# A change to a kernel

A Trainium2 kernel in Tile. Each change is traced through the code before it is run; then its result is given, and at the end why.

## The inputs

From the reference program:

~~~python
D_MODEL = 1024
BATCH = 1
SEQ = 512
DEPTH = 1
DEC_BATCH = 8
DEC_SEQ = 4
PAST_LEN = 256
PAGE_SIZE = 128
D_CONV = 512
CONV_WIDTH = 3
N_HEADS = 8
HEAD_DIM = 64
D_ATTN = N_HEADS * HEAD_DIM
Q_BLOCK = 128
N_GROUPS = 4
EXPERTS_PER_GROUP = 4
N_EXPERTS = N_GROUPS * EXPERTS_PER_GROUP
TOP_K = 2
D_EXPERT = 512
LN_EPS = 1e-5
DEEPNORM_ALPHA = (2 * DEPTH) ** 0.25
DEEPNORM_BETA = (8 * DEPTH) ** -0.25
N_IN = 3 * D_CONV + 3 * D_ATTN + N_HEADS + 2 * D_MODEL
SPLIT_POINTS = (D_CONV, 2 * D_CONV, 3 * D_CONV,
                3 * D_CONV + D_ATTN, 3 * D_CONV + 2 * D_ATTN, 3 * D_CONV + 3 * D_ATTN,
                3 * D_CONV + 3 * D_ATTN + N_HEADS, 3 * D_CONV + 3 * D_ATTN + N_HEADS + D_MODEL)
kernel_name = 'hybrid_conv_fox_hmoe_decode_step'
_drawn_inputs = setup_inputs
def setup_inputs(seed: int = 0) -> dict:
    key = jax.random.key(seed)
    ks = jax.random.split(key, 24)
    n_pages = PAST_LEN // PAGE_SIZE
    n_used = DEC_BATCH * n_pages
    n_pool = n_used + (n_used + 3) // 4
    f32 = jnp.float32
    nrm = lambda k, shape, s: jax.random.normal(k, shape, f32) * s
    page_table = jax.random.permutation(ks[0], n_pool)[:n_used].reshape(DEC_BATCH, n_pages).astype(jnp.int32)
    return {
        'x_prompt': nrm(ks[1], (BATCH, SEQ, D_MODEL), 1.0),
        'x_sample': nrm(ks[2], (DEC_BATCH, DEC_SEQ, D_MODEL), 1.0),
        'cache_k': nrm(ks[3], (DEPTH, n_pool, PAGE_SIZE, N_HEADS, HEAD_DIM), 1.0),
        'cache_v': nrm(ks[4], (DEPTH, n_pool, PAGE_SIZE, N_HEADS, HEAD_DIM), 1.0),
        'cache_logf': jax.nn.log_sigmoid(3.0 + nrm(ks[5], (DEPTH, n_pool, PAGE_SIZE, N_HEADS), 1.0)),
        'state_conv': nrm(ks[6], (DEPTH, DEC_BATCH, CONV_WIDTH - 1, D_CONV), 0.5),
        'page_table': page_table,
        'w_in': nrm(ks[7], (DEPTH, D_MODEL, N_IN), D_MODEL ** -0.5),
        'b_f': 3.0 + nrm(ks[8], (DEPTH, N_HEADS), 0.5),
        'conv_w': nrm(ks[9], (DEPTH, CONV_WIDTH, D_CONV), 0.5),
        'w_conv_out': nrm(ks[10], (DEPTH, D_CONV, D_MODEL), D_CONV ** -0.5),
        'w_attn_out': nrm(ks[11], (DEPTH, D_ATTN, D_MODEL), D_ATTN ** -0.5),
        'w_o': nrm(ks[12], (DEPTH, D_MODEL, D_MODEL), DEEPNORM_BETA * D_MODEL ** -0.5),
        'ln1_g': 1.0 + nrm(ks[13], (DEPTH, D_MODEL), 0.05),
        'ln1_b': nrm(ks[14], (DEPTH, D_MODEL), 0.02),
        'w_group': nrm(ks[15], (DEPTH, D_MODEL, N_GROUPS), D_MODEL ** -0.5),
        'w_router': nrm(ks[16], (DEPTH, D_MODEL, N_EXPERTS), D_MODEL ** -0.5),
        'w1': nrm(ks[17], (DEPTH, N_EXPERTS, D_MODEL, D_EXPERT), D_MODEL ** -0.5),
        'w3': nrm(ks[18], (DEPTH, N_EXPERTS, D_MODEL, D_EXPERT), D_MODEL ** -0.5),
        'w2': nrm(ks[19], (DEPTH, N_EXPERTS, D_EXPERT, D_MODEL), DEEPNORM_BETA * D_EXPERT ** -0.5),
        'ln2_g': 1.0 + nrm(ks[20], (DEPTH, D_MODEL), 0.05),
        'ln2_b': nrm(ks[21], (DEPTH, D_MODEL), 0.02),
    }
def setup_inputs(seed=0):
    import zlib
    import numpy as np
    out = dict(_drawn_inputs(seed))
    spreads = {}
    factors = {'cache_logf': 4.753, 'ln2_b': 2.755}
    for name, (base, spread) in spreads.items():
        noise = np.random.default_rng([zlib.crc32(name.encode()), seed]).standard_normal(out[name].shape)
        drawn = base * np.exp(spread * noise) if base else spread * noise
        out[name] = __import__('jax').numpy.asarray(drawn.astype(out[name].dtype))
    for name, factor in factors.items():
        out[name] = (out[name] * factor).astype(out[name].dtype)
    return out
~~~

## The kernel

This version passes the check below. Parts that the changes do not touch are left out, as marked.

~~~python
from contextlib import ExitStack
import concourse.bass as bass
import concourse.tile as tile
from concourse import mybir
from concourse._compat import with_exitstack
from concourse.masks import make_identity
import concourse._compat as _compat
def _quiet(msg, *args, **kwargs):
    kwargs.pop("level", None)
_compat.warn_once_per_call_stack = _quiet
_compat.log.warn_once_per_call_stack = _quiet
F32 = mybir.dt.float32
F32R = mybir.dt.float32r
BF = mybir.dt.bfloat16
F16 = mybir.dt.float16
I32 = mybir.dt.int32
AF = mybir.ActivationFunctionType
ALU = mybir.AluOpType
AX = mybir.AxisListType.X
PSUM = bass.MemoryType.PSUM
D = 1024
NPR = 512
NSM = 32
T = NPR + NSM
HT = T // 2
NT = 5
NH = 8
HD = 64
PG = 128
NE = 16
NG = 4
EG = 4
NR = NG + NE
DE = 512
EPS = 1e-5
ALPHA = 2.0 ** 0.25
CAP = 96
BIG = 1.0e30
FAR = 1024.0
NRB = 2
NPRE = 6
UN0 = 2
SB = 3
NE0 = 2
TAIL = """add20 add01 mean0- add11 add21 mean1- mean2- square0- inverse0- square1- square2- gain1- copy30 inverse1- gain2-
# ... lines 46 to 48 left out
WB = 4
KC = 2
ORDER = (4, 0, 1, 2, 3)
RING = ["pre"] * NPRE + ["rawb"] * NRB + ["raw"] * 2 + ["whl"] * 4 + ["half"] * 6
LAG = 2
MID = 4
FIRST = (1, 2, 3, 0, 4)
WARM = 8
DIRECT = (0, 2)
LNP = (1, 3)
ZJOB = 2
WK = (6, 4, 7, 5, 3, 16, 3)
XF = 3
VCUT = (0, 2, 5, 8)
RV = (0,)
QK0 = 5
QK1 = 4
XW = 3
CW = 3
X1Q = "gggaa"
ZPE = (3, 4)
AHEAD = 5
THR0 = 20
YB = 2
NXG = 3
VW = 260
LATE = (20, 21)
ACTQ = (19,)
C_XC, C_BG, C_CG, C_Q, C_K, C_V, C_FG, C_GA, C_GB = 0, 512, 1024, 1536, 2048, 2560, 3072, 3080, 4104
@with_exitstack
def layer_kernel(ctx: ExitStack, tc: tile.TileContext, i_, o_):
    nc = tc.nc
    mm = nc.tensor.matmul
# ... lines 82 to 109 left out
    def rows_of(t):
        return 128 if t < 4 else NSM
# ... lines 112 to 114 left out
    const = ctx.enter_context(tc.tile_pool(name="const", bufs=1))
    base_p = ctx.enter_context(tc.tile_pool(name="basep", bufs=1))
    psum = ctx.enter_context(tc.tile_pool(name="psum", bufs=1, space=PSUM))
    ph1 = ExitStack()
    p1 = ph1.enter_context(tc.tile_pool(name="p1", bufs=1))
    pha = ExitStack()
    pa = pha.enter_context(tc.tile_pool(name="pa", bufs=1, side="right"))
    def half(name, shape, dt=F32):
        return base_p.tile(shape, dt, name=name, tag="half", bufs=6)
    def halves_of(name, shape, dt=F32):
        return [half(f"{name}{a}", shape, dt) for a in range(2)]
    def ps_mm(name):
        return psum.tile([128, 2, 512], F32, name=name, tag="mm", bufs=2)
    def ps_s(name):
        return psum.tile([128, 512], F32, name=name, tag="s", bufs=2)
    def ps_t(name):
        return psum.tile([128, 4, 128], F32, name=name, tag="t", bufs=1)
    def ps_o(name):
        return psum.tile([128, 4, 128], F32, name=name, tag="o", bufs=1)
    def ps_4(name):
        return ps_s(name).rearrange("p (a b) -> p a b", a=4)
    def split(src, shape, name, eng=None, rnd=None):
        both = base_p.tile([128, 2] + shape[1:], F32R, name=name + "s", tag="whl", bufs=WB)
        h, l = both[:, 0], both[:, 1]
        if rnd:
            rnd.tensor_copy(h, src)
        else:
            nc.scalar.activation(h, src, AF.Copy)
        (eng or nc.vector).tensor_sub(l, src, h.bitcast(F32))
        return h, l
    def mm3(out, ah, al, bh, bl, first, last):
        mm(out, al, bh, start=first, stop=False)
        mm(out, ah, bl, start=False, stop=False)
        return mm(out, ah, bh, start=False, stop=last)
    onesb = const.tile([128, 128], BF, name="onesb")
    nc.vector.memset(onesb, 1.0)
    def keep_warm(out, n):
        for a in range(n):
            mm(out, onesb, onesb.unsqueeze(1).to_broadcast([128, 4, 128]), start=True, stop=True)
    keep_warm(ps_s("wake"), WARM)
    ident = const.tile([128, 128], F32, name="ident")
    make_identity(nc, ident)
    def f8(name, dt=F32, shape=None):
        return p1.tile(shape or [128, 4, T], dt, name=name, tag="f8", bufs=5)
    def raw_tile(name, w=256):
        return base_p.tile([128, 8, w], F32, name=name, tag="raw", bufs=2)
    def raw_in(c0, name, w=256):
        r = raw_tile(name, w)
        raw_ins.append(nc.sync.dma_start(r, w_in[:, :, c0:c0 + w]))
        return r
    raw_ins = []
    xa = [f8(f"xa{a}", shape=[128, 2, D]) for a in range(3)]
    def x_in(t):
        n = rows_of(t)
        nc.sync.dma_start(xa[t // 2][:n, t % 2], x_p[t * 128:(t + 1) * 128, :] if t < 4 else x_s)
# ... lines 170 to 178 left out
    bfb = pa.tile([128, NH], F32, name="bfb")
    nc.gpsimd.dma_start(bfb, i_["b_f"].to_broadcast([128, NH]))
    cw = p1.tile([128, 3, 4], F32, name="cw")
    nc.gpsimd.dma_start(cw, i_["conv_w"].rearrange("l j (f p) -> p (l j) f", p=128),
                        allow_slow_non_contiguous=True)
    st_sb = p1.tile([16, 512], F32, name="st_sb", tag="stsb")
    nc.gpsimd.dma_start(st_sb, st_rows)
    ptb = pa.tile([128, 16], I32, name="ptb")
    nc.gpsimd.dma_start(ptb, ptab.rearrange("n j -> (n j)").unsqueeze(0).to_broadcast([128, 16]))
    pt16 = pa.tile([16, 1], I32, name="pt16")
    for j in range(2):
        nc.gpsimd.dma_start(pt16[8 * j:8 * j + 8, :], ptab[:, j:j + 1])
    wrr = const.tile([128, 8, NR], F32, name="wrr")
    nc.gpsimd.dma_start(wrr[:, :, :NG], w_g)
    nc.gpsimd.dma_start(wrr[:, :, NG:], w_r)
    gb = const.tile([128, 2, 8], F32, name="gb")
# ... lines 195 to 212 left out
    smp = pa.tile([128, 8, NSM], F32, name="smp")
    sel = const.tile([128, NSM], F32, name="sel")
    halves = [(0, slice(0, HT)), (1, slice(HT, T))]
    def sample_rows(name, smp, w_of, n, part):
        pm = ps_mm(name)
        for i in range(2):
            for c in range(4):
                k = 2 * c + i
                mm(pm[32 * c:32 * c + 32, 0, :n], smp[:, k], w_of(k), start=i == 0, stop=i == 1,
                   skip_group_check=True)
        nc.scalar.activation(part[:, :n], pm[:, 0, :n], AF.Copy)
        mm(pm[:NSM, 1, :n], sel, part[:, :n], start=True, stop=True)
        return pm[:NSM, 1, :n]
    v = pa.tile([128, NT, 512], F32, name="v")
    zf = pa.tile([128, NT, NH], F32, name="zf")
# ... lines 228 to 230 left out
    for un in range(2):
# ... lines 232 to 240 left out
        def w_of(k):
            i = max(i for i in range(3) if cuts[i] <= k)
            return hl[i][0][:, k - cuts[i]], hl[i][1][:, k - cuts[i]]
        for t in (range(NT) if un == 0 else (4, 0, 1, 2, 3)):
# ... lines 245 to 260 left out
            else:
                part = pa.tile([128, VW], F32, name="vpart", tag="at_t", bufs=2)
# ... lines 263 to 271 left out
    lft = pa.tile([128, NT, NH], F32, name="lft")
    def fs(name):
        return pa.tile([128, NT * NH], F32, name=name)
# ... lines 275 to 279 left out
    wtab = const.tile([128, 1], F32, name="wtab")
# ... lines 281 to 292 left out
    identb = const.tile([128, 128], BF, name="identb")
    nc.vector.tensor_copy(identb, ident)
    ones = pa.tile([128, 288], F32, name="ones")
    nc.gpsimd.memset(ones, 1.0)
    upto = pa.tile([128, 128], F32, name="upto")
    nc.gpsimd.affine_select(upto, ones[:, :128], pattern=[[1, 128]], compare_op=ALU.is_ge, fill=0.0,
                            base=0, channel_multiplier=-1)
    upto4 = pa.tile([NSM, NSM], F32, name="upto4")
# ... lines 301 to 303 left out
    cmask = pa.tile([128, 128], BF, name="cmask")
# ... lines 305 to 307 left out
    later = pa.tile([128, 128], F32, name="later")
    nc.gpsimd.affine_select(later, ones[:, :128], pattern=[[-1, 128]], compare_op=ALU.is_gt, fill=0.0,
                            base=0, channel_multiplier=1)
    before = const.tile([128, 128], BF, name="before")
    nc.gpsimd.affine_select(before, ones[:, :128], pattern=[[1, 128]], compare_op=ALU.is_gt, fill=0.0,
                            base=0, channel_multiplier=-1)
    rsel = pa.tile([NH, 4, NH, 4], F32, name="rsel")
# ... lines 315 to 317 left out
    prow = const.tile([128, 1], I32, name="prow")
    nc.gpsimd.iota(prow, pattern=[[0, 1]], base=0, channel_multiplier=1)
    pcol = const.tile([128, 1], F32, name="pcol")
    nc.vector.tensor_copy(pcol, prow)
    slot = const.tile([128, CAP], BF, name="slot")
    nc.gpsimd.iota(slot, pattern=[[1, CAP]], base=1, channel_multiplier=0,
                   allow_small_or_imprecise_dtypes=True)
    rn = pa.tile([128, 2], F32, name="rn")
    rni = pa.tile([128, 2], I32, name="rni")
# ... lines 327 to 329 left out
    coln = p1.tile([128, 2, 8, 4], F32, name="coln", tag="trc", bufs=2)
# ... lines 331 to 334 left out
    smask = pa.tile([128, 2, 32], BF, name="smask")
    for g in range(2):
        a = p1.tile([128, 32], F32, name="sma", tag="tra", bufs=2)
        b = p1.tile([128, 32], F32, name="smb", tag="trb", bufs=2)
# ... lines 339 to 344 left out
    pgi = pa.tile([128, 16], I32, name="pgi")
    nc.vector.tensor_scalar(pgi, ptb, float(PG), pcol, op0=ALU.mult, op1=ALU.add)
    held.close()
    pages = halves_of("pages", [128, 4, 512])
    def page(rows, x, slot_):
        nc.gpsimd.indirect_dma_start(out=pages[slot_ // 4][:, slot_ % 4], out_offset=None, in_=rows,
                                     in_offset=bass.IndirectOffsetOnAxis(ap=pgi[:, x:x + 1], axis=0))
    for x in range(8):
        page(ck_rows, x, x)
    def proj_steps(wh, wl, box, name="pj"):
        pm = ps_mm(name)
        for hf, cs in halves:
            for k in range(8):
                mm3(pm[:, hf, :HT], wh[:, k], wl[:, k], xth[k // 4][:, k % 4, cs], xtl[k // 4][:, k % 4, cs], k == 0, k == 7)
                if k == 3:
                    yield
            if hf == 0:
                yield
        box.append(pm[:, :, :HT])
    def proj(wh, wl):
        box = []
        for _ in proj_steps(wh, wl, box):
            pass
        return box[0]
    def h2(ap):
        return ap.rearrange("p (a b) -> p a b", a=2)
    def cols(raw, c, name):
        return split(raw[:, :, c * 128:(c + 1) * 128], [128, 8, 128], name)
    qT, kT = f8("qT"), f8("kT")
    def qk_steps(un):
        raws = [raw_in(c0 + 256 * un, "wqk") for c0 in (C_Q, C_K)]
        for c in range(2):
            for dst, raw, sc in ((qT, raws[0], HD ** -0.5), (kT, raws[1], 1.0)):
                box = []
                yield from proj_steps(*cols(raw, c, "wqk"), box)
                nc.scalar.activation(h2(dst[:, 2 * un + c]), box[0], AF.Copy, scale=sc)
                yield
    stT = p1.tile([128, 4, 16], F32, name="stT")
    ych, ycl = f8("ych", F32R), f8("ycl", F32R)
    ctl = p1.tile([128, 4, 2 + 16], F32, name="ctl")
    def conv_steps():
        for un in range(2):
# ... lines 387 to 390 left out
            for c in range(2):
# ... lines 392 to 394 left out
                cg = p1.tile([128, T], F32, name="cg", tag="tra", bufs=2)
# ... lines 396 to 400 left out
                U = p1.tile([128, 2 + NPR + 48], F32, name="U", tag="trb", bufs=2)
# ... lines 402 to 408 left out
                V = p1.tile([128, T], F32, name="V", tag="trc", bufs=2)
# ... lines 410 to 422 left out
            for c in range(2):
# ... lines 424 to 426 left out
                V = vs[c]
# ... lines 428 to 431 left out
    def run(gen, n=10 ** 9):
        for _ in range(n):
            if next(gen, run) is run:
                return
# ... lines 436 to 444 left out
    cq = pa.tile([128, 4, NH], F32, name="cq")
    nc.vector.tensor_copy(cq.rearrange("p t h -> p (t h)"), cpv[:, :32])
    esb = pa.tile([NH, NSM], F32, name="esb")
# ... lines 448 to 451 left out
    nege = pa.tile([NH, NSM], F32, name="nege")
# ... lines 453 to 461 left out
    cc = p1.tile([NH, NPR], F32, name="cc", tag="stsb")
# ... lines 463 to 465 left out
    def later_steps():
        yield from qk_steps(1)
        yield from conv_steps()
    rest = later_steps()
    OT = f8("OT")
    ckbs = {}
    qks = {}
    def scores(pr, i):
        if i == 0:
            ckbs[pr] = pa.tile([128, 2, NPR], F32, name="ckb", tag="ckb", bufs=2)
            for hh in range(2):
                nc.gpsimd.dma_start(ckbs[pr][:, hh], cdr[2 * pr + hh:2 * pr + hh + 1, :].to_broadcast([128, NPR]))
        if i == 1:
            both = base_p.tile([128, 2, 2, NPR], F32R, name="qks", tag="whl", bufs=WB)
# ... lines 480 to 485 left out
        nm = pa.tile([128, 3, 2], F32, name="nm", tag="nm", bufs=4)
# ... lines 487 to 500 left out
        for hh in range(2):
            S = Ss[hh]
            h = 2 * pr + hh
            tt = pa.tile([128, 512], F32, name="at_t", tag="at_t", bufs=2)
# ... lines 505 to 507 left out
            pp = pa.tile([128, 512], F32, name="at_p", tag="at_p", bufs=4)
# ... lines 509 to 515 left out
    def weights_t(i, pp):
        ptp = ps_mm("ptp")
        for hh in range(2):
            for j in range(i + 1):
                nc.tensor.transpose(ptp[:, hh, j * 128:(j + 1) * 128], pp[hh][:, j * 128:(j + 1) * 128], ident)
        pt = pa.tile([128, 2, 512], F32, name="at_pt", tag="at_pt", bufs=2)
        n = 128 * (i + 1)
        nc.scalar.activation(pt[:, :, :n], ptp[:, :, :n], AF.Copy)
        return pt
    def values(pr, i, pt):
        po = (ps_t if i % 2 else ps_o)("po")[:, 0]
        for j in range(i + 1):
            for hh in range(2):
                h = 2 * pr + hh
                mm(po[64 * hh:64 * hh + 64], v[:, j, h * HD:(h + 1) * HD], pt[:, hh, j * 128:(j + 1) * 128],
                   start=j == 0, stop=j == i, skip_group_check=True)
        nc.scalar.activation(OT[:, pr, i * 128:(i + 1) * 128], po, AF.Copy)
    jobs = [(pr, i) for pr in range(4) for i in range(4)]
    pp = scores(*jobs[0])
    for x, (pr, i) in enumerate(jobs):
        if x == 13:
            lg = pa.tile([16, PG, NH], F32, name="lg", tag="ckb", bufs=2)
            nc.gpsimd.indirect_dma_start(out=lg.rearrange("p a b -> p (a b)"), out_offset=None, in_=cf_rows,
                                         in_offset=bass.IndirectOffsetOnAxis(ap=pt16[:, 0:1], axis=0))
        if x == ZJOB:
            zero = p1.tile([128, 512], F32, name="zero", tag="stsb")
# ... lines 542 to 557 left out
    lt = pa.tile([128, 16, NH], F32, name="lt", tag="lt")
# ... lines 559 to 565 left out
    dd = pa.tile([128, 2, 64], F32, name="dd", tag="dd")
    nc.vector.tensor_copy(dd, dps[:, 0].rearrange("p (a b) -> p a b", a=2))
    for g in range(2):
        tg = NPR + 16 * g
        qbd = pa.tile([128, 4, 4, 32], F32, name="qbd", tag="at_t", bufs=2)
# ... lines 571 to 577 left out
        eqr = pa.tile([NH, 4, NH, 4], F32, name="eqr", tag="eqr")
# ... lines 579 to 582 left out
        dde = pa.tile([128, 2, 32, 4], F32, name="dde", tag="dde")
# ... lines 584 to 586 left out
        S = ps_s("Ss")
# ... lines 588 to 595 left out
        for j in range(2):
            kts = []
            for n in range(4):
# ... lines 599 to 603 left out
                if n % 2 == 0:
                    kts.append(pa.tile([128, 2, 4, 128], F32, name="kt", tag="at_pt", bufs=2))
# ... lines 606 to 612 left out
        nm = pa.tile([128, 3], F32, name="nms", tag="nm", bufs=4)
        nc.vector.tensor_reduce(nm[:, 0:1], S[:, :288], axis=AX, op=ALU.max, negate=True)
        pp = pa.tile([128, 288], F32, name="sp", tag="at_t", bufs=2)
# ... lines 616 to 624 left out
        pt = pa.tile([128, 3, 128], F32, name="spt", tag="at_pt", bufs=2)
# ... lines 626 to 637 left out
        so = pa.tile([128, 512], F32, name="so", tag="at_p", bufs=4)
# ... lines 639 to 651 left out
    for t in range(NT):
# ... lines 653 to 656 left out
        ko = pa.tile([128, 4, 128], F32, name="ko", tag="at_p", bufs=4)
# ... lines 658 to 665 left out
    cpo = p1.tile([2, 512], F32, name="cpo", tag="tra", bufs=2)
# ... lines 667 to 671 left out
    cso = p1.tile([16, 512], F32, name="cso", tag="tra", bufs=2)
    nc.vector.tensor_copy(cso, cps[:16].rearrange("p a b -> p (a b)"))
    nc.gpsimd.dma_start(cs_o, cso)
    def raw_4k(src, name, tag="raw"):
        r = base_p.tile([128, 4, 512], F32, name=name, tag=tag, bufs=2)
        nc.sync.dma_start(r, src)
        return r
    pha.close()
    pr_p = ctx.enter_context(tc.tile_pool(name="prp", bufs=1, side="right"))
# ... lines 681 to 683 left out
    def piece_of(e, j):
        if j < 4:
            return [2, 2, 512], [(w[:, e, j], i) for i, w in enumerate((w1, w3))]
        return [2, D], [(w2[:, e, 2 * (j - 4):2 * (j - 4) + 2], None)]
    def raw_e(e, j):
        if ring["e"]:
            assert ring["e"][0][0] == (e, j)
            return ring["e"].pop(0)[1]
        return raw_load(e, j)
    def raw_load(e, j):
# ... lines 694 to 700 left out
        elif kind == "pre":
            r = pr_p.tile(shape, F32, name=name, tag="pre", bufs=NPRE)
        elif kind == "raw":
            r = base_p.tile(shape, F32, name=name, tag="raw", bufs=2)
        elif kind == "whl":
            r = base_p.tile(shape, F32, name=name, tag="whl", bufs=WB)
        else:
            r = p2.tile(shape, F32, name=name, tag="rawb", bufs=NRB)
# ... lines 709 to 721 left out
        if ring["n"] > THR0:
            for ld in lds:
                tc.add_manual_dep(ld.ins, loads[-1 - AHEAD].ins.name,
# ... lines 725 to 729 left out
    def branch(w_out, c_gate, sh, sl, first):
        late = []
        def output(f, e, wh, wl, c):
            m = mix[f // 4][:, f % 4]
            py = ps_mm("py")
            for hf, cs in halves:
                for k in range(4):
                    mm3(py[:, hf, :HT], wh[:, k, c * 128:(c + 1) * 128], wl[:, k, c * 128:(c + 1) * 128],
                        sh[:, k, cs], sl[:, k, cs], k == 0, k == 3)
            if first:
                nc.vector.tensor_mul(h2(m), h2(e), py[:, :, :HT])
            else:
                nc.vector.tensor_mul(h2(e), h2(e), py[:, :, :HT])
                nc.vector.tensor_add(m, m, e)
        for un in range(4):
# ... lines 745 to 751 left out
            for c in range(2):
# ... lines 753 to 755 left out
                e = p1.tile([128, T], F32, name="sg", tag=("tra", "trb", "trc")[f % 3], bufs=2)
# ... lines 757 to 779 left out
    p2 = ctx.enter_context(tc.tile_pool(name="p2", bufs=1))
    msm = p2.tile([128, 8, NSM], F32, name="msm", tag="soh", bufs=2)
# ... lines 782 to 785 left out
    for b in range(NXG):
        xgs.append(p2.tile([128, D], F32, name=f"xg{b}"))
# ... lines 788 to 793 left out
    def lnw(i, w):
        for a, nm_ in enumerate((f"ln{i}_g", f"ln{i}_b")):
            nc.sync.dma_start(w[a], i_[nm_].to_broadcast([128, D]))
        return w
    wr3 = p2.tile([128, 2, 8, 32], F32, name="wr3", tag="xgh", bufs=1)
# ... lines 799 to 803 left out
    def small(name, shape, dt=F32):
        return p2.tile([128] + shape, dt, name=name)
    def bc(ap, k):
        return ap.unsqueeze(len(ap.shape)).to_broadcast(list(ap.shape) + [k])
# ... lines 808 to 819 left out
    stt = p2.tile([128, NT, 2, 6], F32, name="stt")
    mvs = p2.tile([128, NT, 5], F32, name="mvs")
    def ln_stats(z, n, t, a):
        nc.vector.bn_stats(stt[:n, t, a], z[:n, a * 512:(a + 1) * 512])
    def ln_scale(n, t):
        m = mvs[:n, t]
        nc.vector.bn_aggr(m[:, 0:2], stt[:n, t])
        i = nc.vector.tensor_scalar(m[:, 2:3], m[:, 1:2], EPS, None, op0=ALU.add)
        nc.scalar.activation(m[:, 2:3], m[:, 2:3], AF.Sqrt)
        nc.vector.reciprocal(m[:, 3:4], m[:, 2:3])
        return m, i
    warm = p2.tile([128, 1], F32, name="warm")
    nc.vector.memset(warm, 1.0)
    def warm_sqrt():
        nc.scalar.activation(warm, warm, AF.Sqrt)
# ... lines 835 to 839 left out
    lpart = p2.tile([128, NT, 128], F32, name="lpart", tag="xgl", bufs=1)
# ... lines 841 to 846 left out
    def parts_of(x, n, cm=None):
# ... lines 848 to 855 left out
        zT = p2.tile([128, 4, 128], F32, name="zT", tag=("hh", "hl")[x % 2], bufs=1)
        zt_last[0] = nc.scalar.activation(zT[:, :, :m], pp[:, :, :m], AF.Copy)
        pl = ps_s("pl")
        for k in range(4):
            mm(pl[32 * k:32 * k + 32, :m], wr3[:, 0, 4 * n + k], zT[:, k, :m], start=True, stop=True,
# ... lines 861 to 864 left out
        if x == NT - 1:
            keep_warm(wk[0], WK[1])
        sums_last.append(nc.vector.tensor_add(lpart[:, x, :m], lpart[:, x, :m], pl[:, :m]))
        mm(pl[:m, 256:256 + NR], lpart[:, x, :m], sel[:, :NR], start=True, stop=True)
        if x == NT - 1:
            keep_warm(wk[0], WK[2])
        sc = mvs[:m, t]
        lg_ = lgt[:m, x]
        nc.vector.scalar_tensor_tensor(lg_, pl[:m, 256:256 + NR], sc[:, 3:4], cm[:m], op0=ALU.mult, op1=ALU.add)
        dv = p2.tile([128, 5, 4, 4], F32, name="dv", tag="dv", bufs=2)
        l5 = lg_.rearrange("p (r j) -> p r j", j=4)
        nc.vector.tensor_sub(dv[:m], l5.unsqueeze(2).to_broadcast([m, 5, 4, 4]),
                             l5.unsqueeze(3).to_broadcast([m, 5, 4, 4]))
        nc.vector.tensor_tensor(dv[:m], dv[:m], thr[:m].unsqueeze(1).to_broadcast([m, 5, 4, 4]), op=ALU.is_gt)
        nc.vector.tensor_reduce(rank[:m, x].rearrange("p (r i) -> p r i", i=4), dv[:m], axis=AX, op=ALU.add)
        nc.vector.tensor_single_scalar(goh[:m, x], rank[:m, x, :NG], 0.0, op=ALU.is_equal)
        nc.vector.scalar_tensor_tensor(asb[:m, x], rank[:m, x, NG:].rearrange("p (g e) -> p g e", g=NG), 1.0,
                                       goh[:m, x].unsqueeze(2).to_broadcast([m, NG, EG]),
                                       op0=ALU.is_le, op1=ALU.mult)
        if x < NT - 1:
            mm(pps[:, (x + 1) * NE:NT * NE],
               onesb, asb[:, x].rearrange("p g e -> p (g e)").unsqueeze(1).to_broadcast([128, NT - 1 - x, NE]),
               start=x == 0, stop=False, skip_group_check=True)
    def ln1_out(x):
# ... lines 889 to 891 left out
        x1 = p2.tile([128, D], F32, name="x1", tag="y", bufs=YB)
# ... lines 893 to 896 left out
        else:
            for a in range(2):
                cs = slice(512 * a, 512 * a + 512)
                with tc.issue_after((cm_last if a else agg_last).ins):
                    nc.vector.scalar_tensor_tensor(x1[:m, cs], res[t][:m, cs], sc[:, 0:1], ln_g[:m, cs],
                                                   op0=ALU.subtract, op1=ALU.mult)
                if a == 0:
                    nc.scalar.activation(x1[:m, cs], x1[:m, cs], AF.Copy, scale=sc[:, 3:4])
                    nc.gpsimd.tensor_add(x1[:m, cs], x1[:m, cs], ln_b[:m, cs])
                else:
                    with tc.issue_after(sums_last[-1].ins):
                        nc.vector.scalar_tensor_tensor(x1[:m, cs], x1[:m, cs], sc[:, 3:4], ln_b[:m, cs],
                                                       op0=ALU.mult, op1=ALU.add)
        q = {"s": nc.sync, "a": nc.scalar, "g": nc.gpsimd}
        rows = slice(t * 128, t * 128 + m)
# ... lines 912 to 921 left out
    for n in range(2):
        cs = slice(n * 512, (n + 1) * 512)
        hl = []
        for a in range(2):
            raw = raw_o[2 * n + a]
            for b in range(2):
                hl.append(split(raw[:, 2 * b:2 * b + 2], [128, 2, 512], "wo"))
        for x in (FIRST if n == 0 else range(NT)):
            t = order[x]
            if (n, x) == (0, 3):
                ones2 = p2.tile([128, 128], F32, name="ones2", tag="soh", bufs=2)
                nc.gpsimd.memset(ones2, 1.0)
                wsum = p2.tile([128, 2, 32], F32, name="wsum", tag="dv", bufs=2)
                nc.vector.tensor_reduce(wsum, wr3.rearrange("p a k j -> p a j k"), axis=AX, op=ALU.add)
                pcb = ps_s("pcb")
                mm(pcb[:, :64], ones2, wsum.rearrange("p a j -> p (a j)"), start=True, stop=True)
                nc.vector.tensor_copy(cb.rearrange("p a j -> p (a j)"), pcb[:, :64])
            m = rows_of(t)
            if t < 4:
                pm = ps_mm("po")
                mh, ml = (a[t // 2][:, t % 2] for a in (mxh, mxl))
                for k in range(8):
# ... lines 944 to 948 left out
            else:
                part = p2.tile([128, 512], F32, name="opart", tag="su", bufs=1)
                po = sample_rows("pos", msm, lambda k: raw_o[2 * n + k // 4][:, k % 4], 512, part)
            nc.vector.scalar_tensor_tensor(res[t][:m, cs], res[t][:m, cs], ALPHA, po, op0=ALU.mult, op1=ALU.add)
            ln_stats(res[t], m, t, n)
            if n == 1:
                sc, agg_last = ln_scale(m, t)
                cm = p2.tile([128, NR], F32, name="cm", tag="cm", bufs=2)
                nc.vector.scalar_tensor_tensor(sc[:, 4:5], sc[:, 0:1], -1.0, sc[:, 3:4], op0=ALU.mult, op1=ALU.mult)
                cm_last = nc.vector.scalar_tensor_tensor(cm[:m], cb[:m, 0, :NR], sc[:, 4:5], cb[:m, 1, :NR], op0=ALU.mult,
                                               op1=ALU.add)
            if todo:
                todo.pop()()
            todo.append(lambda x=x, n=n: parts_of(x, n))
            if n == 1:
                def both(x=x, cm=cm):
                    parts_of(x, 1, cm)
                    if x < NT - 1:
                        ln1_out(x)
# ... lines 968 to 970 left out
    flat = "p t e -> p (t e)"
    asf = asb.rearrange("p t g e -> p t (g e)")
    mm(pps[:, :NT * NE], before, asf.rearrange(flat), start=False, stop=True, skip_group_check=True)
    keep_warm(wk[0], WK[3])
    pos = small("pos", [NT, NE], BF)
    nc.vector.scalar_tensor_tensor(pos.rearrange(flat), pps[:, :NT * NE], 1.0, asf.rearrange(flat),
                                   op0=ALU.add, op1=ALU.mult)
    E0 = NE - KC
    yhl, ohT = {}, {}
    gat = small("gat", [NE])
    gat2 = small("gat2", [NE, 2])
    gix = small("gix", [NE], I32)
    onehot = {}
    def onehots(e):
        oh = p2.tile([128, NT, CAP], BF, name="soh", tag="soh", bufs=2)
        nc.vector.tensor_tensor(oh, slot.unsqueeze(1).to_broadcast([128, NT, CAP]), bc(pos[:, :, e], CAP),
                                op=ALU.is_equal)
        onehot[e] = oh
        return oh
    def gate_of(e, parts):
        nc.vector.tensor_reduce(gat[:CAP, e:e + 1], parts, axis=AX, op=ALU.add)
        if e < E0:
            nc.scalar.activation(gat2[64:, e, 0:1], gat[:64, e:e + 1], AF.Copy)
            for q in range(4):
                nc.scalar.activation(gat2[32 * q:32 * q + 32, e, 1:2], gat[64:96, e:e + 1], AF.Copy)
    def to_index(e, me):
        return nc.vector.tensor_scalar(gix[:CAP, e:e + 1], me, FAR, None, op0=ALU.add)
    def place(e):
        pmt = ps_s("pmt")
        oh = onehots(e)
        for x in range(NT):
            mm(pmt[:CAP, :5], oh[:, x], mv[:, x, e], start=x == 0, stop=x == NT - 1)
        me = p2.tile([CAP, 1], F32, name="me", tag="me", bufs=2)
        nc.vector.tensor_reduce(me, pmt[:CAP, 0:2], axis=AX, op=ALU.add)
        to_index(e, me)
        gate_of(e, pmt[:CAP, 2:5])
    def gather(e):
        return nc.gpsimd.indirect_dma_start(out=xgs[e % NXG][:CAP], out_offset=None, in_=x1d,
                                     in_offset=bass.IndirectOffsetOnAxis(ap=gix[:CAP, e:e + 1], axis=0),
                                     bounds_check=T - 1, oob_is_err=False)
    def place_early(e):
        oh = onehots(e)
        pm0 = ps_s("pm0")
        for x in range(NT):
            mm(pm0[:CAP, :1], oh[:, x], tokh[:, x:x + 1], start=x == 0, stop=x == NT - 1)
        return to_index(e, pm0[:CAP, :1]), gather(e)
    def gates_early(e):
        oh = onehot[e]
        pg0 = ps_s("pg0")
        for x in range(NT):
            mm(pg0[:CAP, :3], oh[:, x], mv[:, x, e, 2:5], start=x == 0, stop=x == NT - 1)
        gate_of(e, pg0[:CAP, :3])
    gix0, first = place_early(0)
    second = place_early(1)[1]
    keep_warm(wk[0], WK[4])
    gl = lgt[:, :, :NG]
    el = lgt[:, :, NG:]
    oh1 = small("oh1", [NT, NE])
    oh2 = small("oh2", [NT, NE])
    nc.vector.scalar_tensor_tensor(oh1, rank[:, :, NG:], 0.0, asf, op0=ALU.is_equal, op1=ALU.mult)
    nc.vector.tensor_sub(oh2, asf, oh1)
    pick = p2.tile([128, NT, NE], F32, name="pick", tag="dv", bufs=2)
    m1, m2, gm = small("m1", [NT]), small("m2", [NT]), small("gm", [NT])
# ... lines 1034 to 1044 left out
    nc.vector.reciprocal(pg, pg)
    nc.vector.tensor_scalar(pg, pg, 1.0 / ALPHA, None, op0=ALU.mult)
    w2e = small("w2e", [NT])
    nc.vector.tensor_sub(w2e, m2, m1)
# ... lines 1049 to 1057 left out
    gr = p2.tile([128, NT, NE], F32, name="gr", tag="dv", bufs=2)
# ... lines 1059 to 1068 left out
    over = small("over", [NT, NE])
    nc.vector.tensor_scalar(over, pos, float(CAP + 1), None, op0=ALU.is_ge)
    nc.vector.tensor_mul(over, over, gt)
    pmax = small("pmax", [1])
    nc.vector.tensor_reduce(pmax, pos.rearrange(flat), axis=AX, op=ALU.max)
    pmT = ps_s("pmT")
    nc.tensor.transpose(pmT[:1, :128], pmax, ident)
    keep_warm(wk[0], WK[5])
    flag = small("flag", [1])
    nc.vector.tensor_reduce(flag[:1], pmT[:1, :128], axis=AX, op=ALU.max)
    flagi = small("flagi", [1], I32)
    nc.vector.tensor_copy(flagi[:1], flag[:1])
    def rows_by_two(xr):
        return xr.rearrange("c (j p r) -> c j r p", p=128, r=2)
    def x_t(e):
        x = p2.tile([128, 8, CAP], F32, name="xgT", tag=("xgh", "xgl")[e % 2], bufs=1)
# ... lines 1085 to 1101 left out
        return x
    def up_round(g, pab, x, raws, ks):
        out = pab.rearrange("p a b -> p (a b)")[:, 256 * g:256 * g + 256].rearrange("p (a b f) -> p a b f", a=2, f=32)
        for k in ks:
            rhs = raws[k // 2][:, :, k % 2].rearrange("p a (b c f) -> p a b c f", c=4, f=32)
            for c in range(4):
                mm(out[32 * c:32 * c + 32], x[:, k, 32 * g:32 * g + 32], rhs[:, :, :, c], start=k == 0 and g != 1,
                   stop=k == 7, skip_group_check=True)
    def up(e, a, pab, x):
        for j in (2 * a, 2 * a + 1):
            raws = {j: raw_e(e, j)}
            for k in (2 * j, 2 * j + 1):
                for g in range(3):
                    up_round(g, pab, x, raws, (k,))
    def glu(pab):
        ab = pab.rearrange("p a b -> p (a b)")[:, :768].rearrange("p (s a c) -> p s a c", s=3, a=2)
        su = p2.tile([128, 3, 128], F32, name="su", tag="su", bufs=1)
        nc.scalar.activation(su, ab[:, :, 0], AF.Silu)
        nc.vector.tensor_mul(su, su, ab[:, :, 1])
        return su
    def h_t(su, tag="hh"):
        h = p2.tile([128, 4, CAP], F32, name="hT", tag=tag, bufs=1)
        h_done.append(nc.vector.transpose(h.rearrange("p b (g s) -> p g b s", g=3),
                                          su.rearrange("p g (b f) -> p g b f", b=4)))
        return h
    h_done = []
    pe_last = []
    def down_round(r, py, h, raws, ks):
        for k in ks:
            for q in range(4):
                g, c = (q % 2, 2 * (q // 2) + r) if r < 2 else (2, q)
                mm(py[32 * q:32 * q + 32, 256 * r:256 * r + 256], h[:, k, 32 * g:32 * g + 32],
                   raws[k // 2][:, k % 2, 256 * c:256 * c + 256], start=k == 0 and r != 1, stop=k == 3,
                   skip_group_check=True)
    def down(e, h):
        y = p2.tile([CAP, D], F32, name="y", tag="y", bufs=YB)
        py = ps_mm("py").rearrange("p a b -> p (a b)")
        for j in range(2):
            raws = {j: raw_e(e, 4 + j)}
            for k in (2 * j, 2 * j + 1):
                for r in range(3):
                    down_round(r, py, h, raws, (k,))
        nc.scalar.activation(y[:64, :512], py[:64, :512], AF.Copy, scale=gat[:64, e:e + 1])
        nc.scalar.activation(y[:64, 512:], py[64:, :512], AF.Copy, scale=gat2[64:, e, 0:1])
        for q in range(4):
            nc.scalar.activation(y[64:, 256 * q:256 * q + 256], py[32 * q:32 * q + 32, 512:768], AF.Copy,
                                 scale=gat2[32 * q:32 * q + 32, e, 1:2])
        nc.gpsimd.indirect_dma_start(out=acc, out_offset=bass.IndirectOffsetOnAxis(ap=gix[:CAP, e:e + 1], axis=0),
                                     in_=y, in_offset=None, bounds_check=T - 1, oob_is_err=False,
                                     compute_op=ALU.add)
    def down_raws(e):
        return [raw_e(e, 4 + j) for j in range(2)]
    def down_mm(py, raws, n, h, ks=range(4)):
        for k in ks:
            pe_last.append(mm(py[:CAP], h[:, k], raws[k // 2][:, k % 2, n * 512:(n + 1) * 512], start=k == 0,
                              stop=k == 3))
    def onehots_t(e):
        if not ohT:
            ohT["all"] = pr_p.tile([CAP, KC, NT, 128], F32R, name="ohT", tag="pre", bufs=NPRE)
        ohp = psum.tile([CAP, NT, 128], BF, name="ohp", tag="o", bufs=1)
        for x in range(NT):
            nc.tensor.transpose(ohp[:, x], onehot[e][:, x], identb)
        ohT[e] = ohT["all"][:, e - E0]
        nc.vector.tensor_copy(ohT[e], ohp)
    def keep_half(e, n, py):
        cs = slice(n * 512, (n + 1) * 512)
        yh, yl = yhl[e][:, 0, cs], yhl[e][:, 1, cs]
        return (nc.scalar.activation(yh, py, AF.Copy, scale=gat[:CAP, e:e + 1]),
                nc.vector.scalar_tensor_tensor(yl, py, gat[:CAP, e:e + 1], yh.bitcast(F32), op0=ALU.mult,
                                               op1=ALU.subtract))
    def down_kept(e, h):
        yhl[e] = p2.tile([CAP, 2, D], F32R, name="yhl", tag="rawb", bufs=NRB)
        raws = down_raws(e)
        for n in range(2):
            py = ps_s("py")
            down_mm(py, raws, n, h)
            keep_half(e, n, py[:CAP])
    nxt = x_t(0)
    keep_warm(wk[0], WK[6])
    su = None
    for e in range(NE):
        pab = ps_mm("pab")
        cur = nxt
        if e == NE - 1:
            ht = h_t(su)
        up(e, 0, pab, cur)
        if e == 0:
            for a in range(2):
# ... lines 1190 to 1197 left out
        if e == NE - 1:
            down_kept(e - 1, ht)
            for a in range(E0, NE - 1):
                onehots_t(a)
        up(e, 1, pab, cur)
        if e + 1 + NXG < NE:
            place(e + 1 + NXG)
            gather(e + 1 + NXG)
        if e == NE - 1:
            su = glu(pab)
            ht2 = h_t(su, "hl")
            with tc.issue_after(h_done[-1].ins):
                onehots_t(e)
        if su is not None and e < NE - 1:
            (down if e - 1 < E0 else down_kept)(e - 1, ht)
        if e < NE - 1:
            su = glu(pab)
        if e == NE // 2:
            top = nc.values_load(flagi[:1, 0:1], min_val=0, max_val=T)
    zt = []
    def z_load(x):
        t = order[x]
        if x % 2 == 0:
            zt.append(pr_p.tile([128, 2, D], F32, name="z", tag="pre", bufs=NPRE))
        m = rows_of(t)
        z = zt[-1][:m, x % 2]
        if x in DIRECT:
            return
        nc.sync.dma_start(z, x1d[t * 128:t * 128 + m, :])
    def z_add(x):
        t = order[x]
        m = rows_of(t)
        z = zt[x // 2][:m, x % 2]
        if x in DIRECT:
            nc.sync.dma_start(z, acc[t * 128:t * 128 + m, :])
        else:
            nc.gpsimd.dma_start(z, acc[t * 128:t * 128 + m, :], accum_op=ALU.add)
    def z_part(x, e, ns=(0, 1)):
        m = rows_of(order[x])
        for n in ns:
            cs = slice(n * 512, (n + 1) * 512)
            mm(pz[x][n][:m], ohT[e][:, x, :m], yhl[e][:, 1, cs], start=e == E0, stop=False)
            pe_last.append(mm(pz[x][n][:m], ohT[e][:, x, :m], yhl[e][:, 0, cs], start=False,
                              stop=e == NE - 1 and x not in ZPE))
    pz = {}
    def z_bank(x):
        if x == 2:
            pz[x] = [(ps_t, ps_o)[n]("pz2").rearrange("p a b -> p (a b)") for n in range(2)]
        elif x == SB:
            pz[x] = [ps_s("pz3") for n in range(2)]
        else:
            p = ps_mm("pz")
            pz[x] = [p[:, n] for n in range(2)]
        for e in range(E0, NE - 1):
            z_part(x, e)
    for x in range(3):
# ... lines 1254 to 1256 left out
    lw = pr_p.tile([128, 2, D], F32, name="lnw", tag="pre", bufs=NPRE)
# ... lines 1258 to 1264 left out
    junk = p2.tile([128, D], F32, name="junk", tag="y", bufs=YB)
    ws = [p2.tile([128, 8], F32, name=f"ws{t}") for t in range(NT)]
    eps2 = p2.tile([128, 1], F32, name="eps2")
    nc.gpsimd.memset(eps2, EPS / ALPHA ** 2)
    class Rows:
        def __init__(self, t, z, keep=lambda i: i):
            m = rows_of(t)
            self.t, self.m, self.z, self.keep = t, m, z[:m], keep
            self.s, self.nm, self.q, self.r, self.v, self.f, self.s2, self.nf = (ws[t][:m, a:a + 1] for a in range(8))
        def half(self, n):
            return self.z[:, n * 512:(n + 1) * 512]
        def add(self, n, pz):
            self.keep(nc.vector.scalar_tensor_tensor(self.half(n), self.half(n), 1.0, pz[n][:self.m], op0=ALU.mult,
                                                     op1=ALU.add, accum_out=(self.s, self.s2)[n]))
        def copy(self, n, pz):
            self.keep(nc.scalar.activation(self.half(n), pz[n][:self.m], AF.Copy, accum_out=(self.s, self.s2)[n]))
        def mean(self):
            self.keep(nc.vector.tensor_scalar(self.nm, self.s, self.s2, -1.0 / D, op0=ALU.add, op1=ALU.mult))
        def square(self):
            self.keep(nc.scalar.activation(junk[:self.m], self.z, AF.Square, bias=self.nm, accum_out=self.q))
            self.keep(nc.scalar.activation(self.r, self.q, AF.Sqrt, bias=eps2[:self.m], scale=1.0 / D))
        def inverse(self):
            self.keep(nc.vector.reciprocal(self.r, self.r))
        def factor(self, eng):
            k = self.keep
            k(eng.tensor_scalar(self.v, self.q, 1.0 / D, EPS / ALPHA ** 2, op0=ALU.mult, op1=ALU.add))
            if eng is nc.vector:
                self.inverse()
            if eng is nc.vector:
                k(eng.scalar_tensor_tensor(self.f, self.v, self.r, self.r, op0=ALU.mult, op1=ALU.mult))
            else:
                k(eng.tensor_mul(self.f, self.v, self.r))
                k(eng.tensor_mul(self.f, self.f, self.r))
            k(eng.tensor_scalar(self.f, self.f, -0.5, 1.5, op0=ALU.mult, op1=ALU.add))
            k(eng.tensor_mul(self.f, self.f, self.r))
        def gain(self):
            self.keep(nc.vector.scalar_tensor_tensor(self.z, self.z, self.nm, ln_g[:self.m], op0=ALU.add,
                                                     op1=ALU.mult))
        def offset(self):
            self.keep(nc.vector.scalar_tensor_tensor(self.z, self.z, self.f, ln_b[:self.m], op0=ALU.mult,
                                                     op1=ALU.add))
        def offset_half(self, n):
            self.keep(nc.vector.scalar_tensor_tensor(self.half(n), self.half(n), self.f,
                                                     ln_b[:self.m, n * 512:(n + 1) * 512], op0=ALU.mult, op1=ALU.add))
            dst = (y_p[self.t * 128:(self.t + 1) * 128] if self.t < 4 else y_s)[:, n * 512:(n + 1) * 512]
            self.keep((nc.sync, nc.scalar)[n].dma_start(dst, self.half(n)))
        def scale(self):
            self.keep(nc.scalar.activation(self.z, self.z, AF.Copy, scale=self.f))
        def offset_pool(self):
            self.keep(nc.gpsimd.tensor_add(self.z, self.z, ln_b[:self.m]))
        def norm_pool(self):
            self.keep(nc.gpsimd.tensor_mul(self.nf, self.nm, self.f))
            self.keep(nc.gpsimd.tensor_scalar(self.z, self.z, self.f, self.nf, op0=ALU.mult, op1=ALU.add))
        def gain_pool(self):
            self.keep(nc.gpsimd.tensor_mul(self.z, self.z, ln_g[:self.m]))
        def out(self, eng=nc.sync):
            self.keep(eng.dma_start(y_p[self.t * 128:(self.t + 1) * 128, :] if self.t < 4 else y_s, self.z))
    rows = [Rows(t, zt[x // 2][:, x % 2], tc.keep_in_program_order) for x, t in enumerate(order)]
    e = NE - 1
    yhl[e] = p2.tile([CAP, 2, D], F32R, name="yhl", tag="rawb", bufs=NRB)
    py = ps_s("py")
    raws = down_raws(e)
    down_mm(py, raws, 0, ht2)
    keep_half(e, 0, py[:CAP])
    py = ps_s("py")
# ... lines 1330 to 1361 left out
    with tc.If(top > CAP):
        for e in range(E0, NE):
            yo = p2.tile([CAP, D], F32, name="yo", tag="xgl", bufs=1)
# ... lines 1365 to 1379 left out
        with tc.For_i(0, NE, 1) as e:
            gov = p2.tile([128, NT], F32, name="gov")
# ... lines 1382 to 1389 left out
            for n in range(2):
                wt = base_p.tile([128, 1, 4, 512], F32, name="wt2", tag="raw", bufs=2)
                nc.sync.dma_start(wt, w2[:, bass.ds(e, 1), :, n * 512:(n + 1) * 512])
                wdn.append(wt)
            for t in range(NT):
                m = rows_of(t)
                xt = p2.tile([128, D], F32, name="xt", tag="xgl", bufs=1)
                nc.sync.dma_start(xt[:m], x1d[t * 128:t * 128 + m, :])
                xT = p2.tile([128, 8, 128], F32, name="xoT", tag="xgh", bufs=1)
# ... lines 1399 to 1408 left out
                su = p2.tile([128, 512], F32, name="suo", tag="su", bufs=1)
# ... lines 1410 to 1414 left out
                hT = p2.tile([128, 4, 128], F32, name="hoT", tag="hh", bufs=1)
# ... lines 1416 to 1433 left out
_INS = ['x_prompt', 'x_sample', 'cache_k', 'cache_v', 'cache_logf', 'state_conv', 'page_table',
        'w_in', 'b_f', 'conv_w', 'w_conv_out', 'w_attn_out', 'w_o', 'ln1_g', 'ln1_b',
        'w_group', 'w_router', 'w1', 'w3', 'w2', 'ln2_g', 'ln2_b']
_OUTS = [((1, 512, 1024), 'float32'), ((8, 4, 1024), 'float32'),
# ... lines 1438 to 1440 left out
def kernel(**inputs):
# ... lines 1442 to 1448 left out
    for name in _INS:
        a = _np.ascontiguousarray(inputs[name])
        arrays[f"in_{name}_dram"] = a
        ins[name] = nc.dram_tensor(f"in_{name}_dram", a.shape, _mybir.dt.from_np(a.dtype), kind="ExternalInput").ap()
    for i, (shape, dtype) in enumerate(_OUTS):
        dt = _mybir.dt.from_np(_np.dtype(dtype))
        outs.append(nc.dram_tensor(f"out_{i}_dram", shape, dt, kind="ExternalOutput").ap())
# ... lines 1456 to 1460 left out
~~~

## The check

Each version is built for the chip and then run in the instruction-level simulator with its race detector on. The run must end, and the outputs must be finite and agree with the reference within bounds. A version can fail by a data race, a semaphore race, a deadlock, NaN or inf, wrong values, a read of memory that it has not written, or a refusal by the build. The simulator fills memory that was never written with NaN and refuses most reads of bytes that still belong to an earlier tile. Tile gives a tile its slot at its first write; tiles of one tag take their slots in the order in which the code first writes them, while other ready work may be reordered; a deadlock over slots is found when the kernel is built.

## Change 1, to the kernel above

~~~diff
--- before.py
+++ after.py
@@ -971,6 +971,9 @@
     flat = "p t e -> p (t e)"
     asf = asb.rearrange("p t g e -> p t (g e)")
     mm(pps[:, :NT * NE], before, asf.rearrange(flat), start=False, stop=True, skip_group_check=True)
+    full = ps_s("full")
+    for x in range(NT):
+        mm(full[:, :NE], onesb, asf[:, x], start=x == 0, stop=x == NT - 1)
     keep_warm(wk[0], WK[3])
     pos = small("pos", [NT, NE], BF)
     nc.vector.scalar_tensor_tensor(pos.rearrange(flat), pps[:, :NT * NE], 1.0, asf.rearrange(flat),
@@ -1023,6 +1026,15 @@
     gix0, first = place_early(0)
     second = place_early(1)[1]
     keep_warm(wk[0], WK[4])
+    bits = p2.tile([1, NE], F32, name="bits")
+    many = p2.tile([1, 2], F32, name="many")
+    manyi = p2.tile([1, 1], I32, name="manyi")
+    for e in range(NE):
+        nc.gpsimd.memset(bits[:, e:e + 1], float(2 ** e))
+    nc.vector.scalar_tensor_tensor(bits, full[:1, :NE], 64.0, bits, op0=ALU.is_gt, op1=ALU.mult,
+                                   accum_out=many[:, 0:1])
+    nc.vector.tensor_copy(manyi, many[:, 0:1])
+    third_of = nc.values_load(manyi[:1, 0:1], engines=[mybir.EngineType.PE], min_val=0, max_val=2 ** NE - 1)
     gl = lgt[:, :, :NG]
     el = lgt[:, :, NG:]
     oh1 = small("oh1", [NT, NE])
@@ -1107,12 +1119,24 @@
             for c in range(4):
                 mm(out[32 * c:32 * c + 32], x[:, k, 32 * g:32 * g + 32], rhs[:, :, :, c], start=k == 0 and g != 1,
                    stop=k == 7, skip_group_check=True)
+    banks = [ps_mm("moe") for a in range(2)]
+    for b in banks:
+        nc.vector.memset(b[:, 1, :256], 0.0)
+    turn = []
+    def bank():
+        turn.append(0)
+        return banks[len(turn) % 2]
+    def third(e):
+        return tc.If((third_of >> e) & 1 > 0) if e < E0 else ExitStack()
     def up(e, a, pab, x):
         for j in (2 * a, 2 * a + 1):
             raws = {j: raw_e(e, j)}
-            for k in (2 * j, 2 * j + 1):
-                for g in range(3):
+            ks = (2 * j, 2 * j + 1)
+            for k in ks:
+                for g in range(2):
                     up_round(g, pab, x, raws, (k,))
+            with third(e):
+                up_round(2, pab, x, raws, ks)
     def glu(pab):
         ab = pab.rearrange("p a b -> p (a b)")[:, :768].rearrange("p (s a c) -> p s a c", s=3, a=2)
         su = p2.tile([128, 3, 128], F32, name="su", tag="su", bufs=1)
@@ -1135,12 +1159,15 @@
                    skip_group_check=True)
     def down(e, h):
         y = p2.tile([CAP, D], F32, name="y", tag="y", bufs=YB)
-        py = ps_mm("py").rearrange("p a b -> p (a b)")
+        py = bank().rearrange("p a b -> p (a b)")
         for j in range(2):
             raws = {j: raw_e(e, 4 + j)}
-            for k in (2 * j, 2 * j + 1):
-                for r in range(3):
+            ks = (2 * j, 2 * j + 1)
+            for k in ks:
+                for r in range(2):
                     down_round(r, py, h, raws, (k,))
+            with third(e):
+                down_round(2, py, h, raws, ks)
         nc.scalar.activation(y[:64, :512], py[:64, :512], AF.Copy, scale=gat[:64, e:e + 1])
         nc.scalar.activation(y[:64, 512:], py[64:, :512], AF.Copy, scale=gat2[64:, e, 0:1])
         for q in range(4):
@@ -1180,7 +1207,7 @@
     keep_warm(wk[0], WK[6])
     su = None
     for e in range(NE):
-        pab = ps_mm("pab")
+        pab = bank()
         cur = nxt
         if e == NE - 1:
             ht = h_t(su)
~~~

### Trace

1. The hunks, in order.
- Hunk 1: new PSUM tile `full = ps_s("full")` (tag "s", bufs=2, one bank), five accumulating matmuls into `full[:, :NE]`.
- Hunk 2: new SBUF tiles `bits`, `many`, `manyi` in `p2`; 16 GpSimd memsets; a VectorE op reading `full[:1, :NE]`; `values_load` of `third_of` on PE only.
- Hunk 3: two long-lived tiles `banks` (tag "mm", bufs=2); a memset of `b[:, 1, :256]`; `bank()`; `third(e)`, a `tc.If`; `up` moves round g=2 under it.
- Hunk 4: `down` takes `py` from `bank()` and moves round r=2 under `third(e)`.
- Hunk 5: `pab = bank()` in the expert loop.

2. The matmuls into `full`. `onesb` is bf16 [128,128], written by `nc.vector.memset(onesb, 1.0)`. `asf[:, x]` is [128,16]; `asf` already meets the bf16 `before` in a matmul, so the dtypes pair. `start=x == 0` opens the group and `stop=x == NT - 1` ends it. The result on every partition is the token count per expert. Rows 32 to 127 of the sample tile are read by `asf.rearrange(flat)` one line above; their writer lies in left-out lines.

3. Does tag "s" run out of slots while `full` is live? `full` is written at hunk 1 and last read in hunk 2. Between them the code takes `pm0` twice, in `place_early(0)` and `place_early(1)`. With one slot held by `full`, both use the other: the first is released after `to_index(e, pm0[:CAP, :1])`, and the second follows. Two slots are enough for these three tiles.

4. Two more tiles can be live there: `pps`, read after hunk 1 by the `pos` instruction, and `wk[0]`, written by `keep_warm` before and after. Their allocation is left out, so their tags cannot be read. The printed lines bound it: `pl = ps_s("pl")` is taken while `pps` accumulates and while `keep_warm(wk[0], WK[1])` runs, so at most one of the two holds an "s" slot. If that were `pps`, it frees at `pos` and step 3 stands. If it were `wk[0]`, `full` and `wk[0]` would fill both slots and `pm0` would need the reader of `full`; that reader depends only on `full` and `bits`, and ready work may be reordered. No cycle is shown.

5. Hunk 2 operands. `bits[:, e:e + 1]` is written for e = 0..15, all 16 columns, in SBUF, legal for GpSimd. The `scalar_tensor_tensor` has one PSUM input, which the Trainium skill's page "PSUM — Partial Sum Buffer" allows to VectorE. It forms (count > 64) × 2^e and sums into `many[:, 0:1]`; the largest sum, 65535, is exact in fp32. `many[:, 1]` is never read. `max_val=2 ** NE - 1` matches.

6. The condition `(third_of >> e) & 1 > 0`. Python binds `>` looser than `&`, so it reads `((third_of >> e) & 1) > 0`. Slots are numbered from 1 (`base=1` in `slot`), and group g=2 covers columns 64 to 95 of `x`, slots 65 to 96. It is occupied exactly when the count exceeds 64. The bodies hold only `mm` calls, and the value is loaded on PE. Whether Tile accepts a condition held by one engine is not settled by the printed lines, and the Trainium skill does not say.

7. Tag "mm" slots. `banks` take both slots from the memsets until the last use. Both memsets need earlier "mm" tiles released; `nxt = x_t(0)` and `keep_warm(wk[0], WK[6])` come afterwards. Should `wk[0]` or the left-out body of `x_t` use tag "mm", a slot wait would arise; the lines are not printed. After the loop, `z_bank` calls `ps_mm("pz")`; the last read of the banks is `glu(pab)` at e=15, which precedes it. `down_kept` uses `ps_s`.

8. Rotation of `bank()`, which returns `banks[len(turn) % 2]`. e=0: `pab` is call 1, banks[1]; `su` is None, so no `down`. e=1: `pab` call 2, banks[0]; `down(0)` call 3, banks[1]; `glu(pab)` reads banks[0] afterwards. e=7: `pab` call 14, banks[0]; `down(6)` call 15, banks[1]. e=14: `pab` call 28, `down(13)` call 29. e=15: call 30, banks[0]. So `pab` and `py` never coincide, and reuse is ordered by Tile's tracking of the tile.

9. Accumulation after reordering. In `up_round`, g=0 writes columns 0:256, g=1 256:512 (first 2 KiB bank), g=2 512:768 (second bank). At k=0, g=0 starts on quadrants c=0..3, clearing the bits of the first bank; g=1 without `start` overwrites. At j=0 the block runs g=2 with k=0 (`start` true) and k=1, in its own bank. Later j add k=2..7. The condition is the same for all four j of one expert, so the group runs whole or not at all. `down_round` has the same shape: r=2 at 512:768, `start=k == 0 and r != 1`.

10. What is read when the block is skipped? `glu` reads `[:, :768]`; columns 512:768 equal `b[:, 1, :256]`, written by the memset on all 128 partitions. They hold zero or a finite earlier result. `down` reads `py[32 * q:32 * q + 32, 512:768]` under the same cover. Nothing unwritten is read.

11. Do stale values reach an output? The stale third of `su` becomes `h[..., 64:96]`, used only by r=2, skipped under the same bit e: `down(e, h)` gets the expert's own index. For experts 14 and 15, `down_mm` uses all 96 columns, but `third(e)` is an `ExitStack()` for e ≥ E0 = 14, so g=2 always runs. Rows `y[64:]` are scaled by `gat2`, built from `gat[64:96]`, which is a sum over empty one-hot columns, zero; finite × 0 is 0. The scatter therefore adds zero or is dropped by `bounds_check`. The mean load is 544×2/16 = 68, near the limit of 64, so both branches likely occur.

12. The `If` as a scheduling unit. Its inputs are `raws`, `x` or `h`, and the bank, all produced by code before it. `raw_e(e, j)` is called outside the block, so no tile is allocated within. The manual dependencies in `raw_load` link loads to earlier loads, partly left out. The raw tile's release now follows the block, which waits on nothing later in program order. ScalarE and VectorE readers follow the block; their semaphore counts on the skipped path are Tile's to balance. No wait was removed by the diff.

13. Weighing. No fault follows from the printed lines. The riskiest new access is the read of columns 512:768 after a skipped block, closed by `nc.vector.memset(b[:, 1, :256], 0.0)` for finiteness and by the zero gate for value. The open risks are a slot deadlock on "mm" or "s" through left-out tiles, then a refusal of the PE-only condition. The version is expected to pass.

Verdict before the run: it passes the check (chance of passing: 62 in 100).

### Result

The version passed the check.

## Why change 1 passed

A near version read memory that it had not written, or went out of bounds:

~~~text
RuntimeError: Attempt to read data for psum tensor pab_4997 (id: 214) accessed memory that's potentially conflicting with
  - py_4175 (line 127, id: 174)
  - pos_4510 (line 127, id: 190)
~~~

From that version to this one:

~~~diff
--- before.py
+++ after.py
@@ -1120,4 +1120,11 @@
                 mm(out[32 * c:32 * c + 32], x[:, k, 32 * g:32 * g + 32], rhs[:, :, :, c], start=k == 0 and g != 1,
                    stop=k == 7, skip_group_check=True)
+    banks = [ps_mm("moe") for a in range(2)]
+    for b in banks:
+        nc.vector.memset(b[:, 1, :256], 0.0)
+    turn = []
+    def bank():
+        turn.append(0)
+        return banks[len(turn) % 2]
     def third(e):
         return tc.If((third_of >> e) & 1 > 0) if e < E0 else ExitStack()
@@ -1153,5 +1160,5 @@
     def down(e, h):
         y = p2.tile([CAP, D], F32, name="y", tag="y", bufs=YB)
-        py = ps_mm("py").rearrange("p a b -> p (a b)")
+        py = bank().rearrange("p a b -> p (a b)")
         for j in range(2):
             raws = {j: raw_e(e, 4 + j)}
@@ -1201,5 +1208,5 @@
     su = None
     for e in range(NE):
-        pab = ps_mm("pab")
+        pab = bank()
         cur = nxt
         if e == NE - 1:
~~~

The weakest place is the read of columns 512:768 of an "mm" tile when `third(e)` skips its block. `glu` reads `[:, :768]` of `pab` unconditionally, and `down` reads `py[32 * q:32 * q + 32, 512:768]`. Among the matmuls, only round g=2 or r=2 writes that range, and for e < E0 = 14 it runs only when the expert's count exceeds 64.

The rule comes from the check's statement and the message: most reads of bytes that still belong to an earlier tile are refused. The near version took a fresh `ps_mm("pab")` per expert. On a skipped path nothing wrote the range under that name, so the read of `pab_4997` met bytes left by `py_4175` and `pos_4510`. The message names no instruction; the `AF.Silu` activation in `glu` is likely. Before the change, `for g in range(3)` wrote the range every time.

Here `banks` are two tiles that live through the expert loop, and `nc.vector.memset(b[:, 1, :256], 0.0)` writes flat columns 512 to 767 on all 128 partitions under their own name. Later contents are zero or finite earlier results. The stale third of `h` feeds only r=2, skipped under the same bit, and `y[64:]` is scaled by gates summed over empty one-hot columns. Behaviour of the skipped blocks on the chip is not run.

The trace in hindsight. The forecast was right. Step 10 decided it: it equated columns 512:768 with `b[:, 1, :256]` and found the memset as first writer, the lines the near version lacks. Steps 2, 4, 7 and 12 rested partly on left-out lines (the writer of the sample tile's upper rows, the tags of `pps` and `wk[0]`, the body of `x_t`, `raw_load`). The pass settles the slot doubts on "s" and "mm" and the acceptance of a condition loaded on PE only. The near version's refusal likely confirms that at least one block is skipped, which step 11 inferred from the mean load of 68.

To carry over. When a matmul round moves under `tc.If` while its readers stay unconditional, list the PSUM columns only that round writes and check that the same tile is written there on the skipped path, and that the stale values cannot reach an output.
